# A change to a kernel

A Trainium2 kernel in raw Bass. Each change is traced through the code before it is run; then its result is given, and at the end why.

## The inputs

From the reference program:

~~~python
D_MODEL = 1024
BATCH = 1
SEQ = 512
DEPTH = 1
HEAD_DIM = 64
N_HEADS = D_MODEL // HEAD_DIM
NSA_HEADS = N_HEADS // 2
SWA_HEADS = N_HEADS - NSA_HEADS
NSA_KV = 2
NSA_GROUP = NSA_HEADS // NSA_KV
SWA_KV = 2
SWA_GROUP = SWA_HEADS // SWA_KV
MIX_WIDTH = (NSA_HEADS + SWA_HEADS) * HEAD_DIM
SWA_WINDOW = 128
NSA_WINDOW = 512
CMP_LEN = 32
CMP_STRIDE = 16
CMP_HIDDEN = 256
SLC_BLOCK = 64
SLC_TOPK = 16
NSA_BRANCHES = 3
BAND_QBLOCK = 128
SLC_QCHUNK = 64
D_FF = 2816
CONV_WIDTH = 3
ROPE_THETA = 10000.0
RMS_EPS = 1e-6
NEG = -1e30
BIG = 1e9
IN_SIZES = [
    NSA_HEADS * HEAD_DIM,
    NSA_KV * HEAD_DIM, NSA_KV * HEAD_DIM,
    NSA_KV * HEAD_DIM, NSA_KV * HEAD_DIM,
    NSA_KV * HEAD_DIM, NSA_KV * HEAD_DIM,
    NSA_HEADS * NSA_BRANCHES,
    SWA_HEADS * HEAD_DIM,
    SWA_KV * HEAD_DIM, SWA_KV * HEAD_DIM,
]
IN_WIDTH = int(sum(IN_SIZES))
IN_SPLITS = [int(v) for v in np.cumsum(IN_SIZES)[:-1]]
DEPTH_2 = 2
BLOCK_Q = 128
EPS = 1e-6
NEG_INF = -1e30
def setup_inputs(seed=0):
    out = dict(first_inputs(seed))
    for name, value in second_inputs(seed + 1).items():
        if name != "x":
            out[name + "_2"] = value
    return out
def setup_inputs(seed=0):
    import zlib
    import numpy as np
    out = dict(_drawn_inputs(seed))
    spreads = {}
    factors = {'swa_sinks': 6.745,
     'conv_b': 2.997,
     'l0_mla_q_a_norm_2': 8.0,
     'l0_mla_kv_a_norm_2': 2.849,
     'l0_mla_q_norm_2': 8.0,
     'l0_mla_k_norm_2': 8.0,
     'l1_fox_q_norm_2': 4.805,
     'l1_fox_k_norm_2': 5.897}
    for name, (base, spread) in spreads.items():
        noise = np.random.default_rng([zlib.crc32(name.encode()), seed]).standard_normal(out[name].shape)
        drawn = base * np.exp(spread * noise) if base else spread * noise
        out[name] = __import__('jax').numpy.asarray(drawn.astype(out[name].dtype))
    for name, factor in factors.items():
        out[name] = (out[name] * factor).astype(out[name].dtype)
    return out
~~~

## The kernel

This version passes the check below. Parts that the changes do not touch are left out, as marked.

~~~python
from contextlib import ExitStack
import concourse.bass as bass
from concourse import mybir
P = 128
SEQ = 512
D = 1024
NT = SEQ // P
KD = D // P
DFF = 2816
KF = DFF // P
HD = 64
EPS = 1e-6
NEG = -1e30
W = 512
# ... lines 15 to 18 left out
CMP, CMPS = 32, 16
SMALLS = 18
NCB = SEQ // CMPS - 1
# ... lines 22 to 36 left out
        self.sem, self.n, self.base, self.before, self.newest = sem, 0, 0, 0, None
    def own(self):
        self.n += 1
        self.newest = (self.sem, self.base + self.n)
        return self.sem, 1
    def done(self, sem, value):
        self.newest = (sem, value)
        return sem, 1
# ... lines 45 to 47 left out
        self.before, self.n = self.n, 0
# ... lines 49 to 52 left out
def build(nc, A, out):
# ... lines 54 to 86 left out
    def at(name, value):
        name, start = shared.get(name, (name, 0))
        return sem(name), value + start
    def sb(name, shape, dt=F32, ctx=top):
        return ctx.enter_context(nc.sbuf_tensor(name, shape, dt))
    ps = top.enter_context(nc.psum_tensor("ps", [P, 8 * W], F32))
    def bank(b, n=W, at=0, rows=P):
        return ps[0:rows, b * W + at:b * W + at + n]
# ... lines 95 to 98 left out
    gains = sb("gains", [P, 2, D])
# ... lines 100 to 108 left out
    pe_t = sb("pe_t", [HD, 2, 2, CMPS])
# ... lines 110 to 129 left out
    dump = sb("dump", [P, D], BF16)
    rg = sb("rg", [P, 2])
    lay = ExitStack()
    xt_hi = sb("xt_hi", [P, KD, SEQ], F32R, lay)
    xt_lo = sb("xt_lo", [P, KD, SEQ], F32R, lay)
    lay.close()
    lay = ExitStack()
    q_st = sb("q_st", [P, 2, SEQ], F32, lay)
    prob = sb("prob", [P, 4, SEQ], F32, lay)
    prob_t = sb("prob_t", [P, 2, SEQ], F32, lay)
    sb_ln = sb("sb_ln", [P, 4, SEQ], F32, lay)
    lay.close()
    lay = ExitStack()
    f_hi = sb("f_hi", [P, 2, CMPS, 62], F32R, lay)
    f_lo = sb("f_lo", [P, 2, CMPS, 62], F32R, lay)
    f_raw = sb("f_raw", [P, 2, CMPS, 62], F32, lay)
    cat_e = sb("cat_e", [P, NT, 8 * CMP], F32, lay)
    cat_t = sb("cat_t", [P, NT, 8 * CMP], F32, lay)
    lay.close()
    lay = ExitStack()
    x_hold = sb("x_hold", [P, 2 * KD, SEQ], F32, lay)
    u = ExitStack()
    hid_hi = sb("hid_hi", [P, KF, SEQ], F32R, u)
    hid_lo = sb("hid_lo", [P, KF, SEQ], F32R, u)
    u.close()
    u = ExitStack()
    qt1 = sb("qt1", [HD, 16, SEQ], F32, u)
    kt1 = sb("kt1", [HD, 8, SEQ], F32, u)
    vct = sb("vct", [HD, 2, SEQ], F32, u)
    v1 = sb("v1", [P, NT, 6 * HD], F32, u)
    o1 = sb("o1", [P, NT, D], F32, u)
    rope_c = sb("rope_c", [P, NT, HD], F32, u)
    rope_s = sb("rope_s", [P, NT, HD], F32, u)
    gate = sb("gate", [P, NT, 24], F32, u)
    c_add = sb("c_add", [P, NT, CMP], F32, u)
    c_01 = sb("c_01", [P, NT, CMP], F32, u)
    w2_sb = sb("w2_sb", [P, 2, 2, HD], F32, u)
# ... lines 167 to 170 left out
    u.close()
    u = ExitStack()
    qm = sb("qm", [MQK, 8, SEQ], F32, u)
    qs = sb("qs", [HD, 8, SEQ], F32, u)
    ksb = sb("ksb", [HD, 8, SEQ], F32, u)
    v2 = sb("v2", [P, NT, D], F32, u)
    ckv_hi = sb("ckv_hi", [P, SEQ], F32R, u)
    ckv_lo = sb("ckv_lo", [P, SEQ], F32R, u)
    kk = ExitStack()
    km = sb("km", [MQK, 8, SEQ], F32, kk)
    kk.close()
    cq_hi = sb("cq_hi", [P, 2, SEQ], F32R, kk)
    cq_lo = sb("cq_lo", [P, 2, SEQ], F32R, kk)
    kk.close()
    u.close()
    u = ExitStack()
    qf = sb("qf", [HD + 2, 16, SEQ], F32, u)
    kf = sb("kf", [HD + 2, 16, SEQ], F32, u)
# ... lines 189 to 192 left out
    logit_t = sb("logit_t", [16, SEQ], F32, u)
    decay = sb("decay", [P, NT, 16], F32, u)
    u.close()
    u = ExitStack()
    c_raw = sb("c_raw", [2 * KF, 4, P], F32, u)
    pe_raw = sb("pe_raw", [CMPS, 2, P], F32, u)
# ... lines 199 to 202 left out
    turn = sb("turn", [P, NT, ROPE // 2], F32, u)
    turn_i = sb("turn_i", [P, NT, ROPE // 2], I32, u)
    red = sb("red", [P, NT, ROPE // 2], F32, u)
    u.close()
    u_hold = sb("u_hold", [P, 2 * KF * SEQ], F32, lay)
    top.push(lay.pop_all())
    tok3 = tok[:, :].rearrange("p (t n) -> p t n", t=NT)
    tok_b = gains[:, :, :].rearrange("p a n -> p (a n)")[:, 0:NT * 4 * MQK].rearrange("p (t n) -> p t n", t=NT)
    xn = tok[:, 0:2 * D].rearrange("p (s n) -> p s n", s=2)
    half_u = tok[:, 0:4 * W].rearrange("p (s n) -> p s n", s=4)
    def cols(w, c0, n, kts):
        return w.rearrange("(k p) c -> p k c", p=P)[:, kts, c0:c0 + n] if isinstance(c0, int) else \
            w.rearrange("(k p) c -> p k c", p=P)[:, kts, bass.ds(c0, n)]
    class Phase:
# ... lines 217 to 232 left out
    def sp_slab(e, n, parts):
        if not isinstance(n, int) or n >= 2:
            e.wait_ge(split, 2 * n - 2)
        for off, src in parts:
            k, c = src.shape[1], src.shape[2]
# ... lines 238 to 242 left out
            e.dma_start(dst, src).then_inc(raw_full[n_slot(n)], 32 // len(parts))
# ... lines 244 to 252 left out
    def gain_load(e, n, wait=None):
        if wait:
            e.wait_ge(*wait)
        rows = GAINS[n]
        col = 0
        for r in rows:
            w = r.shape[-1]
            e.dma_start(gains[:, n % 2, col:col + w], r.partition_broadcast(P)).then_inc(
                sem(f"gain_full{n % 2}"), 32 // len(rows))
            col += w
# ... lines 263 to 287 left out
    def _(e):
        ph = phases
        for t in range(NT):
            e.dma_start(h[:, t, :], A["x"][0, t * P:(t + 1) * P, :]).then_inc(sem(f"h_full{t}"), 16)
        gain_load(e, 0)
        for i, (c0, n) in enumerate(IN1):
            sp_group(e, ph["in1"].g0 + i, two_kt(A["w_in"][0], c0, n))
            if i == 0:
                gain_load(e, 1)
        gain_load(e, 2, at("n0_xn", NT))
        for kv in range(2):
            w1 = A["cmp_w1"][0, kv]
            sp_group(e, ph["cmp"].g0 + kv,
                     [[(0, cols(w1, 0, 256, slice(4 * s, 4 * s + 4)))] for s in range(4)], 256)
        with e.Fori(0, 2) as c:
            sp_group(e, c + ph["out1"].g0, two_kt(A["w_out"][0], c * W, W))
        gain_load(e, 3, at("n1_xn", NT))
        def mid1():
            gain_load(e, 4, at("out1_res", NT))
            gain_load(e, 5, at("n3_xn", NT))
        sp_ffn(e, ph["up1"], ph["down1"], A["w_up"][0], A["w_up"][0], DFF, A["w_down"][0], mid1)
# ... lines 309 to 314 left out
        gain_load(e, 6, at("in2_tp", 35))
        gain_load(e, 7)
# ... lines 317 to 323 left out
        gain_load(e, 8, at("n6_xn", NT))
# ... lines 325 to 331 left out
    def split_slab(e, grp, s, width):
# ... lines 333 to 337 left out
        e.tensor_scalar(w_hi[:, s, 0:width], r, 1.0, 0.0, ALU.mult, ALU.add).then_inc(split, 1)
        e.wait_ge(split, 2 * n + 1)
        e.tensor_tensor(w_lo[:, s, 0:width], r, w_hi[:, s, 0:width].bitcast(F32), ALU.subtract).then_inc(split, 1)
    def split_cols(e, grp, s, k, n):
# ... lines 342 to 347 left out
        e.tensor_scalar(view(w_hi[:, s, :]), view(raw[:, s % 2, :]), 1.0, 0.0, ALU.mult, ALU.add).then_inc(split, 1)
        e.wait_ge(split, 2 * m + 1)
        e.tensor_tensor(view(w_lo[:, s, :]), view(raw[:, s % 2, :]), view(w_hi[:, s, :].bitcast(F32)),
                        ALU.subtract).then_inc(split, 1)
# ... lines 352 to 360 left out
    def stage_queries(e, ph, q_src, rows, iters, ready, before=None):
        for s, v in ready:
            e.wait_ge(s, v)
        def one_head(hd, hh):
            e.tensor_copy(q_st[0:rows, hh, :], q_src(hd)).then_inc(sem(f"{ph}_q"), 1)
# ... lines 366 to 373 left out
    def heads(t, hd, off=0, m=None):
# ... lines 375 to 378 left out
    def _(e):
# ... lines 380 to 390 left out
        sel = lambda t, op, fill, base, pat, ch: e.affine_select(
            out=t, in_=t, compare_op=op, fill=fill, base=base, pattern=pat, channel_multiplier=ch).then_inc(consts, 1)
# ... lines 393 to 438 left out
    T_IN1 = [
# ... lines 440 to 463 left out
    def t_plan(t_lists):
        plan, n = [], {"a": 0, "d": 0}
        for c, units in enumerate(t_lists):
            for un in units:
                k = "a" if un[3] == "a" else "d"
                n[k] += 1
                plan.append((c, un, k, n[k]))
        return plan
# ... lines 472 to 478 left out
    def pe_turn(e, name, plan, c, tok_waits):
        if any(p[0] == c for p in plan):
            for s, v in tok_waits:
                e.wait_ge(s, v)
        for i, (cc, (off, w, _, _), _, _) in enumerate(plan):
            if cc != c:
                continue
            if i >= 4:
                emptied(e, name, plan, i - 4)
            for t in range(NT):
                m = e.transpose(bank(ODD[i % 4], P, t * P, w), staged(name, c)[:, t, off:off + w], ident[:, :])
            m.then_inc(sem(f"{name}_tp"), 1)
    def pe_project(e, name, chunks, plan, turns, tok_waits, xt, turn, hooks={}):
# ... lines 492 to 502 left out
        def narrow(c, s):
            if s == 0:
                e.wait_ge(*at(f"{name}_copy", 4 * wide(name, c)))
            for k in range(2):
                kt = 2 * s + k
                m = mm3(e, bank(EVEN[0], SEQ, 0, 16), w_hi[:, s, k * W:k * W + 16], w_lo[:, s, k * W:k * W + 16],
                        xt_hi[:, kt, :], xt_lo[:, kt, :], kt == 0, kt == KD - 1)
            m.then_inc(slab_used, 1)
        def slab_there(c, s):
            e.wait_ge(split, 2 * (4 * g0 + chunks[c][1] + s + 1))
# ... lines 513 to 529 left out
        for c in range(1, len(chunks)):
            for s in range(chunks[c][2]):
                slab_there(c, s)
                if chunks[c][0] == 16:
                    narrow(c, s)
                    continue
                if c == 2 and name == "in2":
                    emptied(e, name, plan, 2)
                for t in range(NT):
                    if s == 0:
                        e.wait_ge(*at(f"{name}_copy", 4 * wide(name, c) - 3 + t))
                        if chunks[c - 1][0] == 16 and t == 0:
                            e.wait_ge(*at("fox_logits", 1))
                    m = tile(c, s, t)
                m.then_inc(slab_used, 1)
                for x in turns.get((c, s), ()):
                    pe_turn(e, name, plan, x, tok_waits(x))
                if (c, s) in hooks:
                    hooks[c, s]()
        pe_turn(e, name, plan, len(chunks) - 1, tok_waits(len(chunks) - 1))
    def x_model(k, t):
        return xt_hi[:, k, t * P:(t + 1) * P], xt_lo[:, k, t * P:(t + 1) * P]
    def x_hidden(k, t):
        return hid_hi[:, k, t * P:(t + 1) * P], hid_lo[:, k, t * P:(t + 1) * P]
    def wide(name, c):
        return c - 1 if name == "in3" and c > 1 else c
    def tile_done(e, name, c, t, slabs_end):
# ... lines 557 to 560 left out
    EVEN, ODD = (0, 4, 1, 5), (2, 6, 3, 7)
# ... lines 562 to 572 left out
    def pe_to_xt(e, name, src, ready, t):
        e.wait_ge(*ready(t))
        for q in range(2):
# ... lines 576 to 578 left out
            for k in range(4):
                m = e.transpose(bank(turn_bank(name, i), P, k * P), src(t)[:, (4 * q + k) * P:(4 * q + k + 1) * P],
# ... lines 581 to 689 left out
    def pe_attend(e, cfg):
# ... lines 691 to 720 left out
        def fill(times, place):
            for _ in range(times):
                e.matmul(place, ident_b[:, :], dump[:, 0:W], start=True, stop=True)
        for s, v in cfg.get("start", ()):
# ... lines 725 to 730 left out
        fill(FILL, bank(6))
        turn_probs(0, 0)
        def body(j, last):
            for k in range(1, 9):
# ... lines 735 to 741 stand in the diff
    att = {
        "nsa": dict(name="nsa", iters=8, look=3, dh=HD, band=False, mask=causal,
                    k=lambda hd: heads(kt1, hd // 4 + 2), v=lambda hd: columns(v1, hd // 4),
                    banks=[at("cat_fin", NT)]),
        "swa": dict(name="swa", iters=4, look=3, dh=HD, band=True, mask=causal,
                    k=lambda hd: heads(kt1, hd // 4 + 6), v=lambda hd: columns(v1, hd // 4 + 4),
                    banks=[at("nsa_ofree", 66)]),
        "att2": dict(name="att2", iters=4, look=3, dh=MQK, band=False, mask=causal,
                     k=lambda hd: heads(km, hd), v=lambda hd: columns(v2, hd),
                     start=[at("in2_tpa", 16), at("in2_tpd", 19), at("in2_copy", 32)], banks=[]),
        "stk": dict(name="stk", iters=4, look=3, dh=HD, band=False, mask=strict,
                    k=lambda hd: heads(ksb, hd), v=lambda hd: columns(v2, hd + 8),
                    banks=[at("att2_ofree", 34)]),
        "fox": dict(name="fox", iters=8, look=3, dh=HD + 2, band=False, mask=causal,
                    k=lambda hd: heads(kf, hd), v=lambda hd: columns(v3, hd),
# ... lines 757 to 759 left out
    def _(e):
        def turn_smalls():
# ... lines 762 to 764 left out
            for kv in range(2):
                for par in range(2):
                    m = e.transpose(bank(6, CMPS, (2 * kv + par) * CMPS, HD), pe_raw[:, kv, par * HD:(par + 1) * HD],
                                    ident[0:CMPS, 0:CMPS])
# ... lines 769 to 772 left out
        def turn(name):
            return lambda t: pe_to_xt(e, name, xn_of, xn_ready(name), t)
        tokd = {0: 4, 1: 8, 2: 12, 3: 16, 4: 20}
        each = lambda widths: [(n, 4 * c, 4, 2, x_model) for c, n in enumerate(widths)]
        pe_project(e, "in1", each([n for _, n in IN1]), t_plan(T_IN1), {(c, 2): (c - 1,) for c in range(1, 5)},
                   lambda c: [at("in1_copy", 4 * c + 4), at("in1_tok", tokd[c]), at("pre_out", 1)], "n0", turn("n0"),
                   {(1, 0): turn_smalls})
        e.wait_ge(*at("in1_copy", 20))
        e.wait_ge(*at("in1_tpa", 13))
        e.wait_ge(*at("in1_tpd", 13))
        g0 = phases["cmp"].g0
        for kv in range(2):
            for s in range(4):
                e.wait_ge(split, 2 * (4 * (g0 + kv) + s + 1))
                if s == 0:
                    e.wait_ge(*at("cmp_f", kv + 1))
                for k in range(4):
                    pp = 4 * s + k
                    m = mm3(e, bank(kv, 256, 0, 62), f_hi[:, kv, pp, :], f_lo[:, kv, pp, :],
                            w_hi[:, s, k * 256:(k + 1) * 256], w_lo[:, s, k * 256:(k + 1) * 256],
                            pp == 0, pp == CMPS - 1)
                m.then_inc(slab_used, 1)
        for kv in range(2):
            e.wait_ge(*at("cmp_gelu", kv + 1))
            for x in range(2):
                m = e.transpose(bank(2, 62, (2 * kv + x) * 62), chid[0:62, kv, x * P:(x + 1) * P],
                                ident[0:62, 0:62])
            m.then_inc(sem("cmp_tp"), 1)
        e.wait_ge(*at("cmp_ht", 1))
# ... lines 802 to 804 left out
        for hd in range(2):
            for x in range(2):
                m = e.matmul(bank(hd, HD, 0, NCB), chid_t[:, 1, x, hd * NCB:(hd + 1) * NCB], w2_sb[:, 1, x, :],
# ... lines 808 to 810 left out
        for i in range(NT):
            for hd in range(8):
                m = e.matmul(bank(4 + i // 2, CMP, i % 2 * 8 * CMP + hd * CMP), qt1[:, hd, i * P:(i + 1) * P],
                             kct[:, hd // 4, :], start=True, stop=True)
# ... lines 815 to 828 left out
        pe_attend(e, att["swa"])
# ... lines 830 to 837 left out
        pe_project(e, "in2", [(*chunk, x2.get(c, x_model)) for c, chunk in enumerate(IN2)], t_plan(T_IN2),
# ... lines 839 to 849 left out
        plan = t_plan(T_IN3)
# ... lines 851 to 874 left out
    def small_loads(e):
        full = sem("small_full")
        ld = lambda dst, src: e.dma_start(dst, src).then_inc(full, 16)
# ... lines 878 to 884 left out
        for dst, src in ((inv_f, A["inv_freq"]), (sink, A["swa_sinks"][0]), (g_qa, A["l0_mla_q_a_norm_2"]),
                         (g_kva, A["l0_mla_kv_a_norm_2"]), (g_mq, A["l0_mla_q_norm_2"]),
                         (g_mk, A["l0_mla_k_norm_2"]), (f_bias, A["l1_fox_f_bias_2"])):
# ... lines 888 to 895 left out
    def act_rstd(e, od, name, k, n, a=0):
# ... lines 897 to 900 left out
    def act_square(e, od, src, n, column, sq, value):
        if od.newest:
            e.wait_ge(*od.latest())
        e.activation(dump[:, 0:n], src, ACT.Square, accum_out=ss[:, column:column + 1]).then_inc(
            *od.done(*at(sq, value)))
    def act_high(e, od, name, t):
        for i in (2 * t, 2 * t + 1):
            q = i % 2
            e.wait_ge(*at(f"{name}_tp", i + 1))
            e.activation(xt_hi[:, 4 * q:4 * q + 4, t * P:(t + 1) * P],
                         bank(turn_bank(name, i)).rearrange("p (k s) -> p k s", k=4), ACT.Copy).then_inc(
# ... lines 912 to 952 left out
    def act_turned(e, od, name, plan, c):
        for i, (cc, (off, w, dst, kind), _, count) in enumerate(plan):
# ... lines 955 to 957 left out
            if kind == "s":
                e.activation(dst[0], bank(ODD[i % 4]), ACT.Copy).then_inc(*od.done(*at(f"{name}_tph", i + 1)))
            else:
                dst, scale = dst
                src = bank(ODD[i % 4], W, 0, w)
                if scale is None:
                    e.activation(dst, src, ACT.Copy).then_inc(*od.done(*at(f"{name}_tpa", count)))
                else:
                    e.activation(dst, src, ACT.Copy, scale=scale).then_inc(*od.done(*at(f"{name}_tpa", count)))
# ... lines 967 to 986 left out
    def act_up(e, od, name, conv_layer):
        g0 = phases[name].g0
        def chunk(gi, even):
# ... lines 990 to 1012 left out
            for k in range(2):
                src = half_u[:, 2 * k + (0 if conv_layer else 1), :]
                high = hid_tile(hid_hi, 2 * gi + k)
                wait_apart(e, *at(f"{name}_h", 2 * gi + (k + 1)))
                e.activation(high, src, ACT.Copy).then_inc(*od.done(*at(f"{name}_hi", 2 * gi + (k + 1))))
# ... lines 1018 to 1035 left out
    def act_attend(e, od, cfg):
# ... lines 1037 to 1053 left out
        def turned(j, k):
# ... lines 1055 to 1058 left out
            e.activation(prob_t[:, k % 2, 0:n], bank(4 + k % 2, n), ACT.Copy).then_inc(
# ... lines 1060 to 1062 left out
    def act_stick(e, od, cfg):
# ... lines 1064 to 1078 left out
        def fin(j, k):
            o = cfg["v"](2 * j + k // 4)(3 - k % 4)
            wait_apart(e, *at(f"{name}_pv", 8 * j + (k + 3)))
            e.activation(o, bank(6 + k % 2, HD), ACT.Copy).then_inc(*od.done(*at(f"{name}_ofree", 8 * j + (k + 3))))
# ... lines 1083 to 1097 left out
    def _(e):
        od = Order(sem("act_own"))
# ... lines 1100 to 1113 left out
        plan = t_plan(T_IN1)
        g0 = phases["in1"].g0
        def copy1(c):
            cp = sem("in1_copy")
            def put(t):
                last = 4 * c + t + 1
                if c in (0, 3):
                    e.activation(tok3[:, t, 0:W], bank(EVEN[t]), ACT.Copy, scale=0.125).then_inc(*od.done(cp, last))
                elif c == 1:
                    e.activation(tok3[:, t, 0:384], bank(EVEN[t], 384), ACT.Copy).then_inc(*od.own())
                    e.activation(v1[:, t, 0:P], bank(EVEN[t], P, 384), ACT.Copy).then_inc(*od.done(cp, last))
                else:
                    e.activation(tok3[:, t, 0:P], bank(EVEN[t], P), ACT.Copy).then_inc(*od.own())
                    if c == 2:
                        e.activation(gate[:, t, :], bank(EVEN[t], 24, 256), ACT.Exp, scale=-1.0).then_inc(*od.own())
                    v_at = P if c == 2 else 2 * P
                    e.activation(v1[:, t, v_at:v_at + P], bank(EVEN[t], P, P), ACT.Copy).then_inc(*od.done(cp, last))
            return put
        for c in range(5):
            act_copies(e, od, "in1", c, 4 * (g0 + c + 1), copy1(c), plan, True)
            act_turned(e, od, "in1", plan, c)
        for kv in range(2):
            e.wait_ge(*at("cmp_raw", kv + 1))
            e.activation(f_hi[:, kv, :, :], f_raw[:, kv, :, :], ACT.Copy).then_inc(*od.done(*at("cmp_fh", kv + 1)))
        for kv in range(2):
            e.wait_ge(slab_used, 4 * (phases["cmp"].g0 + kv + 1))
            e.activation(chid[0:62, kv, :], bank(kv, 256, 0, 62), ACT.Gelu_apprx_tanh).then_inc(
                *od.done(*at("cmp_gelu", kv + 1)))
        e.preload_act_table_set(EXP_LN)
        for i in range(2):
            e.wait_ge(*at("cat_e", i + 1))
            a = cat_e[:, 2 * i:2 * i + 2, :]
            e.activation(a, a, ACT.Exp).then_inc(*od.done(*at("cat_x", i + 1)))
        for i in range(2):
            e.wait_ge(*at("cat_tp", i + 1))
            e.activation(cat_t[:, 2 * i:2 * i + 2, :].rearrange("p a b -> p (a b)"), bank(6 + i), ACT.Copy).then_inc(
                *od.done(*at("cat_pt", i + 1)))
        act_attend(e, od, att["nsa"])
        act_attend(e, od, att["swa"])
# ... lines 1153 to 1156 left out
        plan = t_plan(T_IN2)
        g2 = phases["in2"].g0
        def copy2(c):
            cp = sem("in2_copy")
            def put(t):
                last = 4 * c + t + 1
                if c == 0:
                    e.activation(tok3[:, t, 0:384], bank(EVEN[t], 384), ACT.Copy).then_inc(*od.own())
                    e.activation(k_rope[:, t, :], bank(EVEN[t], ROPE, 384), ACT.Copy).then_inc(*od.own())
# ... lines 1166 to 1171 left out
                elif c in (SQ, SK):
                    e.activation(tok3[:, t, 0:W], bank(EVEN[t]), ACT.Copy, scale=0.125 if c == SQ else 1.0).then_inc(
                        *od.done(cp, last))
                elif c == SV:
                    e.activation(v2[:, t, W:D], bank(EVEN[t]), ACT.Copy).then_inc(*od.done(cp, last))
                elif c in (Q0, Q1):
                    e.activation(tok3[:, t, 0:384], bank(EVEN[t], 384), ACT.Copy).then_inc(*od.done(cp, last))
                    act_head_squares(e, od, "in2", HEAD_CHUNKS[c], t, tok3[:, t, 0:384])
                else:
                    rows = staged("in2", c)[:, t, 0:384].rearrange("p (h d) -> p h d", d=MQK)
                    kv = bank(EVEN[t]).rearrange("p (h d) -> p h d", d=P)
                    e.activation(rows[:, :, 0:HD], kv[:, :, 0:HD], ACT.Copy).then_inc(*od.own())
                    e.activation(rows[:, :, HD:MQK], k_rope[:, t, :].unsqueeze(1).broadcast_to([P, 4, ROPE]),
                                 ACT.Copy).then_inc(*od.own())
                    a = (c == K1) * 4 * HD
                    e.activation(v2[:, t, a:a + 4 * HD].rearrange("p (h d) -> p h d", d=HD), kv[:, :, HD:P],
                                 ACT.Copy).then_inc(*od.done(cp, last))
# ... lines 1189 to 1204 left out
        plan = t_plan(T_IN3)
        g3 = phases["in3"].g0
        def copy3(c):
            cp = sem("in3_copy")
            def put(t):
                last = 4 * wide("in3", c) + t + 1
                if c < 5:
                    rows = tok3[:, t, :].rearrange("p (h d) -> p h d", d=66)[:, :, 0:HD]
                    e.activation(rows, bank(EVEN[t]).rearrange("p (h d) -> p h d", d=HD), ACT.Copy).then_inc(
                        *od.done(cp, last))
                    act_head_squares(e, od, "in3", FOX_CHUNKS[c], t, rows)
                else:
                    e.activation(v3[:, t, (c - 5) * W:(c - 4) * W], bank(EVEN[t]), ACT.Copy).then_inc(*od.done(cp, last))
            return put
        for c in range(7):
# ... lines 1220 to 1222 left out
            if c == 0:
                e.wait_ge(slab_used, 4 * (g3 + 2))
                e.activation(logit_t[:, :], bank(EVEN[0], SEQ, 0, 16), ACT.Copy).then_inc(
# ... lines 1226 to 1239 left out
    def dve_refine(e, od, name, k, n, a=0):
# ... lines 1241 to 1246 left out
        e.scalar_tensor_tensor(out=r, in0=q, scalar=1.5, in1=r, op0=ALU.add, op1=ALU.mult).then_inc(*od.own())
        e.wait_ge(*od.latest())
    def dve_rstd(e, od, name, k, n, count, a=0):
        e.tensor_scalar(var[:, a:a + n], ss[:, a:a + n], 1.0 / count, EPS, ALU.mult, ALU.add).then_inc(
            *od.done(*at(f"{name}_var", k)))
        dve_refine(e, od, name, k, n, a)
    def dve_low(e, od, name, t):
        for i in (2 * t, 2 * t + 1):
# ... lines 1255 to 1257 left out
            e.tensor_tensor(xt_lo[:, 4 * q:4 * q + 4, t * P:(t + 1) * P],
                            bank(turn_bank(name, i)).rearrange("p (k s) -> p k s", k=4), hi, ALU.subtract).then_inc(
                *od.done(*at(f"{name}_lo", i + 1)))
    def dve_norm_tile(e, od, name, gain, src, parts, t, lag):
# ... lines 1262 to 1267 left out
        else:
            e.wait_ge(*at(f"{name}_sq", t + 1 if name in WHOLE else NT + t + 1))
            if name not in WHOLE:
                e.tensor_tensor(ss[:, a:a + 1], ss[:, a:a + 1], ss[:, a + 1:a + 2], ALU.add).then_inc(*od.own())
# ... lines 1272 to 1277 left out
        for x in range(parts):
            cs = slice(x * D // parts, (x + 1) * D // parts)
            e.scalar_tensor_tensor(out=xn[:, t % 2, cs], in0=src[:, cs], scalar=rstd[:, a + x:a + x + 1],
                                   in1=gains[:, gain % 2, cs], op0=ALU.mult, op1=ALU.mult).then_inc(
# ... lines 1282 to 1287 left out
    def dve_out(e, od, name, post_gain, norm, gain, lag):
        y = scratch[:, :, :]
        if name not in POSTS:
            for t in range(NT):
                out_done(e, name, 0, t)
                e.tensor_tensor(h[:, t, 0:W], out_half(name, 0, t), h[:, t, 0:W], ALU.add).then_inc(
                    *od.done(*at(f"{name}_res", t + 1)))
        for t in range(NT):
            if name in POSTS:
                a = 8 + 2 * t
                e.wait_ge(*at(f"{name}_sq", NT + t + 1))
                e.tensor_tensor(ss[:, a:a + 1], ss[:, a:a + 1], ss[:, a + 1:a + 2], ALU.add).then_inc(*od.own())
# ... lines 1300 to 1308 left out
                e.tensor_tensor(h[:, t, :], h[:, t, :], y.rearrange("p a b -> p (a b)"), ALU.add).then_inc(
                    *od.done(*at(f"{name}_res", t + 1)))
            else:
                out_done(e, name, 1, t)
                e.tensor_tensor(h[:, t, W:D], out_half(name, 1, t), h[:, t, W:D], ALU.add).then_inc(
# ... lines 1314 to 1318 left out
    def dve_turned(e, od, name, plan, c):
        for i, (cc, (off, w, dst, kind), _, count) in enumerate(plan):
            if cc != c or kind == "a":
                continue
            if kind == "s":
                e.wait_ge(*at(f"{name}_tph", i + 1))
                e.tensor_tensor(dst[1], bank(ODD[i % 4]), dst[0].bitcast(F32), ALU.subtract).then_inc(
                    *od.done(*at(f"{name}_tpd", count)))
            else:
                e.wait_ge(*at(f"{name}_tp", i + 1))
                dst, scale = dst
                src = bank(ODD[i % 4], W, 0, w)
                if scale is None:
                    e.tensor_copy(dst, src).then_inc(*od.done(*at(f"{name}_tpd", count)))
                else:
                    e.tensor_scalar(dst, src, scale, None, ALU.mult).then_inc(*od.done(*at(f"{name}_tpd", count)))
    def swapped_halves(e, od, x, nh, half, cos, sin, room, done):
# ... lines 1336 to 1342 left out
        e.tensor_tensor(v, v, cos.unsqueeze(1).broadcast_to([P, nh, 2 * half]), ALU.mult).then_inc(*od.own())
        e.wait_ge(*od.latest())
        e.tensor_tensor(v, v, s, ALU.add).then_inc(*done())
    def head_norms(e, od, name, c, nth, k, nh, dh, stride, after, between=None):
        def view(t):
            return staged(name, c)[:, t, 0:nh * stride].rearrange("p (h d) -> p h d", d=stride)[:, :, 0:dh]
        for t in range(NT):
# ... lines 1350 to 1352 left out
            e.tensor_reduce(ss[:, nh * t:nh * (t + 1)], s, AX.X, ALU.add).then_inc(*od.done(*at(f"{name}_red", i + 1)))
# ... lines 1354 to 1362 left out
    def dve_up(e, od, name, conv_layer):
        g0 = phases[name].g0
        per = 4 if conv_layer else 0
        def chunk(gi, even):
            if conv_layer:
                for j in range(4):
# ... lines 1369 to 1373 left out
                    e.scalar_tensor_tensor(out=y[:, 1:], in0=bank((ODD, EVEN)[even][j], W - 1), scalar=tap(1),
                                           in1=y[:, 1:], op0=ALU.mult, op1=ALU.add).then_inc(*od.own())
                    e.wait_ge(*od.latest())
                    e.scalar_tensor_tensor(out=y[:, 2:], in0=bank((ODD, EVEN)[even][j], W - 2), scalar=tap(0),
                                           in1=y[:, 2:], op0=ALU.mult, op1=ALU.add).then_inc(
# ... lines 1379 to 1395 left out
            for k in range(2):
                e.wait_ge(*at(f"{name}_hi", 2 * gi + (k + 1)))
                src = half_u[:, 2 * k + (0 if conv_layer else 1), :]
                e.tensor_tensor(hid_tile(hid_lo, 2 * gi + k), src,
                                hid_tile(hid_hi, 2 * gi + k).bitcast(F32), ALU.subtract).then_inc(
# ... lines 1401 to 1407 left out
        od.newest = at(f"{name}_lo", 22)
    def dve_attend(e, od, cfg, fin_steps, per):
# ... lines 1410 to 1424 left out
        def fin(j, k):
# ... lines 1426 to 1428 left out
            if cfg["band"]:
                e.tensor_tensor(r, den[:, c:c + 1], esink[:, c:c + 1], ALU.add).then_inc(*od.own())
# ... lines 1431 to 1441 left out
    def dve_stick(e, od, cfg):
        name = cfg["name"]
        def weights(j, k):
# ... lines 1445 to 1447 left out
            e.scalar_tensor_tensor(out=sp, in0=z, scalar=0.0, in1=sp, op0=ALU.max, op1=ALU.add).then_inc(*od.own())
            e.wait_ge(*od.latest())
            e.tensor_tensor_scan(r[:, ::-1], one[:, 0:1].broadcast_to([P, n]), sp[:, ::-1], 0.0,
                                 ALU.mult, ALU.add).then_inc(*od.own())
            e.wait_ge(*od.latest())
            e.tensor_tensor(r, z, r, ALU.subtract).then_inc(*od.done(*at(f"{name}_w", 8 * j + (k + 1))))
# ... lines 1454 to 1465 left out
    def _(e):
        od = Order(sem("dve_own"))
# ... lines 1468 to 1479 left out
        for k in range(2):
            e.tensor_scalar(turn[:, :, :], ang[:, :, :], 0.15915494309189535, 0.25 * k, ALU.mult, ALU.add).then_inc(
# ... lines 1482 to 1489 left out
            for part, src in ((TWO_PI_HI, ang), (TWO_PI_MID, red), (TWO_PI_LO, red)):
                e.scalar_tensor_tensor(out=red[:, :, :], in0=turn[:, :, :], scalar=-part, in1=src[:, :, :],
                                       op0=ALU.mult, op1=ALU.add).then_inc(*od.own())
                e.wait_ge(*od.latest())
            if k:
                e.tensor_scalar(red[:, :, :], red[:, :, :], 1.5707963267948966, None, ALU.add).then_inc(*od.own())
# ... lines 1496 to 1499 left out
        for i, g in enumerate((g_mq, g_mk)):
            tail = g[:, HD:MQK]
            swapped = tail.rearrange("p (a b) -> p a b", a=2)[:, ::-1, :].unsqueeze(1).broadcast_to(
                [P, NT, 2, ROPE // 2])
            e.tensor_tensor(m_table[:, i, 0, :, :], m_cos[:, :, :], tail.unsqueeze(1).broadcast_to([P, NT, ROPE]),
                            ALU.mult).then_inc(*od.own())
            e.tensor_tensor(m_table[:, i, 1, :, :].rearrange("p t (a b) -> p t a b", a=2),
                            m_sin[:, :, :].rearrange("p t (a b) -> p t a b", a=2), swapped, ALU.mult).then_inc(*od.own())
        e.wait_ge(*at("pre_tp", 1))
        e.tensor_copy(conv[:, :, :].rearrange("p a b -> p (a b)"), bank(7, 8 * KF)).then_inc(*od.own())
        e.tensor_copy(pe_t[:, :, :, :].rearrange("p a b c -> p (a b c)"), bank(6, 4 * CMPS, 0, HD)).then_inc(
            *od.done(*at("pre_out", 1)))
        plan = t_plan(T_IN1)
        for c in range(5):
            for t in range(NT):
                e.wait_ge(*at("in1_copy", 4 * c + t + 1))
                pieces = {0: [(0, 8)], 1: [(0, 2), (256, 2)], 2: [(0, 2)], 3: [(0, 8)], 4: [(0, 2)]}[c]
                for x, (off, nh) in enumerate(pieces):
                    if x or t:
                        e.wait_ge(*od.latest())
                    done = (lambda: od.done(*at("in1_tok", 4 * c + t + 1))) if x == len(pieces) - 1 else od.own
                    swapped_halves(e, od, tok3[:, t, off:off + nh * HD], nh, HD // 2, rope_c[:, t, :],
                                   rope_s[:, t, :], scratch[:, 1, :], done)
            if c == 2:
                e.tensor_scalar(gate[:, :, :], gate[:, :, :], 1.0, None, ALU.add).then_inc(*od.own())
                e.wait_ge(*od.latest())
                e.reciprocal(gate[:, :, :], gate[:, :, :]).then_inc(*od.own())
            dve_turned(e, od, "in1", plan, c)
        e.wait_ge(*at("in1_tpa", 13))
        e.wait_ge(*at("in1_tpd", 13))
        for kv in range(2):
            for hd in range(2):
                src = (vct[:, hd, :] if kv else kt1[:, hd, :]).rearrange("d (c s) -> d c s", s=CMPS)
                for par in range(2):
                    for hf in range(2):
                        op = e.tensor_tensor(
                            f_raw[par * HD:(par + 1) * HD, kv, 8 * hf:8 * hf + 8, hd * NCB:(hd + 1) * NCB],
                            src[:, hf:hf + NCB, par::2].rearrange("d c s -> d s c"),
                            pe_t[:, kv, par, 8 * hf:8 * hf + 8].unsqueeze(2).broadcast_to([HD, 8, NCB]), ALU.add)
                        if hd and par and hf:
                            op.then_inc(*od.done(*at("cmp_raw", kv + 1)))
                        else:
                            op.then_inc(*od.own())
        for kv in range(2):
            e.wait_ge(*at("cmp_fh", kv + 1))
            e.tensor_tensor(f_lo[:, kv, :, :], f_raw[:, kv, :, :], f_hi[:, kv, :, :].bitcast(F32),
                            ALU.subtract).then_inc(*od.done(*at("cmp_f", kv + 1)))
        e.wait_ge(*at("cmp_tp", 2))
        e.tensor_copy(chid_t[:, :, :, :].rearrange("p a b c -> p (a b c)"), bank(2, 4 * 62)).then_inc(
            *od.done(*at("cmp_ht", 1)))
        e.wait_ge(*at("cmp_kv", 2))
        e.tensor_copy(kct[:, :, 0:NCB], bank(3, 62, 0, HD).rearrange("p (h c) -> p h c", h=2)).then_inc(*od.own())
        for gq in range(2):
            for x in range(4):
                op = e.tensor_copy(vbd[32 * x:32 * x + NCB, gq, HD * x:HD * (x + 1)], bank(gq, HD, 0, NCB))
# ... lines 1555 to 1563 left out
        for i, a in enumerate(halves):
            e.tensor_tensor(a, bank(4 + i).rearrange("p (t h c) -> p t h c", t=2, h=8),
                            c_add[:, 2 * i:2 * i + 2, :].unsqueeze(2).broadcast_to(shape), ALU.add).then_inc(*od.own())
# ... lines 1567 to 1569 left out
            e.tensor_tensor(a, a, rows[i].unsqueeze(3).broadcast_to(shape), ALU.subtract).then_inc(
                *od.done(*at("cat_e", i + 1)))
        for i, a in enumerate(halves):
            e.wait_ge(*at("cat_x", i + 1))
            e.tensor_tensor(a, a, c_01[:, 2 * i:2 * i + 2, :].unsqueeze(2).broadcast_to(shape), ALU.mult).then_inc(
                *od.own())
            e.wait_ge(*od.latest())
            e.tensor_reduce(sums[i], a, AX.X, ALU.add).then_inc(*od.own())
# ... lines 1578 to 1582 left out
            e.tensor_tensor(a, a, sums[i].unsqueeze(3).broadcast_to(shape), ALU.mult).then_inc(
                *od.done(*at("cat_p", i + 1)))
        for i in range(NT):
            e.wait_ge(*at("cat_o", i + 1))
            g_c = gate[:, i, :].rearrange("p (h b) -> p h b", b=3)[:, :, 0:1].broadcast_to([P, 8, HD])
# ... lines 1588 to 1590 left out
        def fin_nsa(j, k, r, free, value):
            hd, i = 2 * j + k // 4, 3 - k % 4
            hq, branch = hd % 8, hd // 8 + 1
# ... lines 1594 to 1596 left out
            e.scalar_tensor_tensor(out=o, in0=bank(6 + k % 2, HD), scalar=r, in1=o, op0=ALU.mult,
                                   op1=ALU.add).then_inc(*od.done(free, value))
# ... lines 1599 to 1609 left out
        plan = t_plan(T_IN2)
        e.wait_ge(*at("in2_copy", 4))
        e.tensor_scalar(var[:, 0:4], ss[:, 0:4], 1.0 / QR, EPS, ALU.mult, ALU.add).then_inc(*od.own())
        e.tensor_scalar(var[:, 4:8], ss[:, 4:8], 1.0 / KVR, EPS, ALU.mult, ALU.add).then_inc(
# ... lines 1614 to 1643 left out
        def forget_gates():
            e.wait_ge(*at("fox_turned", 1))
            x = decay[:, :, :]
            e.tensor_tensor(x, bank(7, 64, 64).rearrange("p (t h) -> p t h", t=NT),
                            f_bias[:, :].unsqueeze(1).broadcast_to([P, NT, 16]), ALU.add).then_inc(*od.own())
# ... lines 1649 to 1652 left out
            e.scalar_tensor_tensor(out=logf[:, :, :], in0=x, scalar=0.0, in1=logf[:, :, :], op0=ALU.min,
                                   op1=ALU.subtract).then_inc(*od.done(*at("fox_logf", 1)))
# ... lines 1655 to 1657 left out
        plan = t_plan(T_IN3)
# ... lines 1659 to 1700 left out
~~~

## The check

Each version is built for the chip and then run in the instruction-level simulator with its race detector on. The run must end, and the outputs must be finite and agree with the reference within bounds. A version can fail by a data race, a semaphore race, a deadlock, NaN or inf, wrong values, a read of memory that it has not written, or a refusal by the build. The simulator fills memory that was never written with NaN and refuses most reads of bytes that still belong to an earlier tile.

## Change 1, to the kernel above

~~~diff
--- before.py
+++ after.py
@@ -735,7 +735,7 @@
                 ahead(scores, j, k + look, last)
                 ahead(turn_probs, j, k, last)
                 values(j, k - 1)
-                fill({'stk': 3}.get(name, 0), bank(4 + (k - 1) % 2))
+                fill({'stk': 2, 'att2': 1, 'swa': 1}.get(name, 0), bank(4 + (k - 1) % 2))
         with e.Fori(0, iters - 1) as j:
             body(j, False)
         body(iters - 1, True)
~~~

### Trace

1. One hunk, one line, in `body` of `pe_attend`. The dictionary goes from `{'stk': 3}` to `{'stk': 2, 'att2': 1, 'swa': 1}`. `stk` issues one filler matmul fewer per step, while `att2` and `swa` issue one where they issued none; `nsa` and `fox` stay at 0. Each filler reads `ident_b` and `dump[:, 0:W]` and writes all 512 columns of bank 4 or 5. No semaphore, shape or allocation changes.

2. Operands: `e.matmul(place, ident_b[:, :], dump[:, 0:W], start=True, stop=True)`. `dump` is `[P, D]` BF16, so the moving operand is 128 x 512, and the output is 128 x 512 fp32, which is 2 KiB or exactly one bank. `fill(FILL, bank(6))` is the same instruction form in the same function, run for every configuration. The operands are legal.

3. Bank sequence for one `j`: k=1 fills bank 4, k=2 bank 5, k=5 bank 4, k=8 bank 5. `turned` on ScalarE reads `bank(4 + k % 2, n)` into `prob_t[:, k % 2, 0:n]`. At step k, then, the filler hits the bank that held turned block k-1, while block k sits in the other bank.

4. Could ScalarE still be reading that bank when the filler writes it? The call just before is `values(j, k - 1)`, whose product must read `prob_t[:, (k - 1) % 2, :]`, and the activation writing that slot is the very instruction that reads the bank. The wait inside `values` is among the left-out lines, but such a wait covers both the write of `prob_t` and the read of the bank, since it is one instruction. TensorE takes the filler after that wait on its own stream. At k=1 this is block 0 and bank 4; at k=8 it is block 7 and bank 5.

5. Does the filler damage a block not yet evacuated? By step k, `ahead(turn_probs, j, k, last)` has written bank 4+k%2, the opposite bank. Block k+1 goes into the filler's bank only in the next step, later on TensorE. The Trainium skill's tensor-engine page says matmuls start and complete in program order, so those transposes land on top of the filler. ScalarE reads block k+1 only once its transposes have signalled. At the wrap, k=8 turns the next head's block 0 into bank 4 while the filler takes bank 5; the next trip's k=1 rewrites bank 5 afterwards.

6. `start=True` clears written bits over the whole bank. The Trainium skill's PSUM page confines that to the 2 KiB bank. The open value products are in `bank(6 + k % 2, HD)`, as both `fin` functions show, so their sums are untouched. With `look=3`, scores have banks 0 to 3 left to them, though the line naming them is not printed.

7. `swa` is banded, so `n` may be under 512 and the filler covers columns beyond those the next transposes rewrite. ScalarE reads only `0:n`, and `n` is the turned width, so filler values never enter `prob_t`.

8. Does anyone still own banks 4 and 5 when `att2` or `swa` begins? `att2` waits for `in2_copy` 32, eight chunks of four, which drains the `EVEN` banks 0, 4, 1, 5. `swa` follows `nsa`, whose own blocks used banks 4 and 5, and the first filler comes only after block 0 of `swa` has been turned and copied.

9. After the last trip (k=8, bank 5) the next TensorE work is the output projection after `swa`, or `stk` after `att2`. Both write from the same queue, later; their readers wait on those later matmuls. A filler has no `then_inc`, but any later TensorE increment follows its completion if a matmul or transpose carries it.

10. Is `dump` rewritten while a filler reads it? The printed writer is `act_square`, on ScalarE. In `act_attend` the printed activation writes `prob_t`, not `dump`. Squares after `swa` concern results of projections issued behind its last filler, and those after `att2` follow `stk`, whose fillers already read `dump` later still. The opening FILL reads the same bytes earlier in each phase, so the data exists and is finite.

11. `stk` at 2 removes only a matmul that nobody reads or counts; its remaining fillers keep the same bank and place, and no wait goes with the removed one.

12. Weighing: no fault is found. The riskiest new access is the filler over bank 4+(k-1)%2 against ScalarE's evacuation. It is closed by `values(j, k - 1)`, which needs that evacuation's output. The remaining doubt is in the unprinted waits. The forecast is a pass.

Verdict before the run: it passes the check (chance of passing: 90 in 100).

### Result

The version failed with a data race.

~~~text
RaceCondition: Single-core race (core 0)
WRITE(dump) without proper synchronization with prior op READ(dump) which is PE instruction #1474, but this WRITE is only synchronized with PE instructions through #1473.
Prior Instruction I-4176 :  PE Matmult out=[dt.float32@ps_set+2560:[[4096, 128], [1, 512]]] in=[dt.bfloat16@dump_set:[[1024, 128], [1, 512]], dt.bfloat16@ident_b_set:[[128, 128], [1, 128]]] start_tensor_calc=True stop_tensor_calc=True tile_size=(128, 128) tile_position=(0, 0) 
Current Instruction I-10977 : ACT Activation wait:S[swa_pt]>=32 out=[dt.bfloat16@dump_set:[[1024, 128], [1, 512]], dt.float32@ss_set:[[32, 128], [1, 1]]] in=[dt.float32@o1_set:[[4096, 128], [1, 512]], 0, 1, 0] func=ActivationFunctionType.Square  update:S[norm_sq]++1
~~~

## Trying a fix

The message says that the ScalarE `Square` into `dump` is ordered only after PE instruction #1473, while PE #1474 still reads `dump`. That matmul writes `ps_set+2560`, and 2560 = 5 * 512, so it is a filler into bank 5. In the last trip of `swa`, `values(j, 7)` is issued at k=8 and this filler follows it; nothing counts it. The Square belongs to ACT and reads `o1` tile 0, which block 7 finishes, since `3 - 7 % 4` is 0. Its wait `swa_pt` >= 32 covers block 7's copy, and likely an `ofree` wait covers the last product, but neither covers the filler behind that product. The added entry `'swa': 1` set this off; step 10 wrongly put the Squares after projection results. One repair is to leave no uncounted reader behind the last counted product. Dropping the k=8 filler when `last` holds does so for every configuration and keeps the new counts elsewhere, without a new semaphore.

~~~diff
--- before.py
+++ after.py
@@ -736,5 +736,6 @@
                 ahead(turn_probs, j, k, last)
                 values(j, k - 1)
-                fill({'stk': 2, 'att2': 1, 'swa': 1}.get(name, 0), bank(4 + (k - 1) % 2))
+                if not last or k < 8:
+                    fill({'stk': 2, 'att2': 1, 'swa': 1}.get(name, 0), bank(4 + (k - 1) % 2))
         with e.Fori(0, iters - 1) as j:
             body(j, False)
~~~

Every remaining `swa` filler now precedes the last value product on TensorE, and the message shows the Square already ordered through #1473, just before the reported reader. No filler carries an increment, so no count or wait moves, and no space changes. The guard also drops the closing fillers of `att2` and `stk`, whose results nobody reads. A second race, hidden in the left-out waits around the new `att2` fillers, is the remaining risk and looks small. Chance of passing: 93 in 100.

The patched version passed the check.

The pass confirms that the closing filler was the reader left uncovered in `swa`; the patched version was not run on a chip. It cures that fault by removing the unordered read. It gives up the k=8 filler of the last trip, also in `att2` and `stk`, where no run showed a race and none tested the guard alone. That an `ofree` wait covers the last product was a guess at left-out lines, marked likely; the message shows only that some ordering reaches PE #1473. The Square reads only columns 0 to 511 of `o1` tile 0, and the lines that place the `swa` heads in `o1` are left out, so it is not shown that block 7 writes the columns it reads.

## Why change 1 failed

The deciding rule is the message's: a write must be synchronized with every earlier read of the same bytes by another engine. `act_square` waits in its printed lines only on `od.latest()`, ScalarE's newest own event. Before the change `swa` issued no filler inside `body`, so its last value product was also its last TensorE instruction, and no read of `dump` stood behind it.

On a chip the overlap would only change the filler's product, which nothing reads: by the Trainium skill matmuls complete in program order, so later writes land on top of bank 5. The square itself goes only to the scratch `dump`; the wanted sum goes to `ss`. By the code only the checker objects; not run on a chip.

The trace in hindsight. Step 10 asked the right question and closed it with "Squares after `swa` concern results of projections issued behind its last filler". That was assumed, and the message's input `o1` refutes it.

The printed loads already pointed there: `gain_load(e, 3, at("n1_xn", NT))` reuses the slot of gain 1 and stands before `at("out1_res", NT)`, which suggests that a norm lies between attention and the residual of `out1`.

Step 9 says "any later TensorE increment follows its completion". That is no help, since ScalarE waits on no such increment before the square. Its claim that the output projection comes next is likely wrong too: turning the normalized rows should come first.

Step 10's `att2` part likely stands: further TensorE work that ScalarE waits for follows. The patched version does not test it, because its guard removes the closing filler there as well. Step 12 ranked the bank first and dropped `dump`.

To carry over. When an unsignalled matmul is added, find the next writer of its SBUF operands on another engine or by DMA, and check that this writer is ordered, directly or through another engine, after a TensorE increment on that matmul or on a later one, or after a TensorE drain behind it.
